# A change to a kernel

A Trainium2 kernel in raw Bass. Each change is traced through the code before it is run; then its result is given, and at the end why.

## The inputs

From the reference program:

~~~python
D_MODEL = 1024
BATCH = 1
SEQ = 256
DEPTH = 1
HEAD_DIM = 64
N_HEADS_FOX = 8
N_HEADS_DIL = 8
D_FOX = N_HEADS_FOX * HEAD_DIM
D_DIL = N_HEADS_DIL * HEAD_DIM
D_MIX = D_FOX + D_DIL
D_PROJ = 3 * D_FOX + 3 * D_DIL + N_HEADS_FOX
DIL_PATTERNS = ((128, 1), (512, 4), (2048, 16))
BLOCK = 128
ROPE_THETA = 10000.0
N_GROUPS = 4
EXPERTS_PER_GROUP = 8
N_EXPERTS = N_GROUPS * EXPERTS_PER_GROUP
TOP_K_INNER = 2
D_EXPERT = 512
EPS = 1e-6
NEG = -1e30
FORGET_BIAS_INIT = 3.0
CHUNK = 64
MIX_WIDTH = D_MODEL
LRU_WIDTH = MIX_WIDTH // 2
LRU_BLOCKS = 8
LRU_BLOCK = LRU_WIDTH // LRU_BLOCKS
CONV_WIDTH = 4
LRU_C = 8.0
ATT_WIDTH = MIX_WIDTH - LRU_WIDTH
ATT_HEADS = 8
ATT_HEAD_DIM = ATT_WIDTH // ATT_HEADS
LEFT_CHUNKS = 8
BAND_CHUNKS = LEFT_CHUNKS + 1
REL_CLIP = 128
MEM_LEN = 256
MEM_HEADS = 4
MEM_HEAD_DIM = D_MODEL // MEM_HEADS
PEER_HEADS = 8
N_KEYS = 128
N_EXPERTS_2 = N_KEYS * N_KEYS
PEER_TOPK = 16
PEER_KEY_DIM = 128
PEER_QUERY_DIM = 2 * PEER_KEY_DIM
PEER_BLOCK = 128
def setup_inputs(seed=0):
    out = dict(first_inputs(seed))
    for name, value in second_inputs(seed + 1).items():
        if name != "x":
            out[name + "_2"] = value
    return out
def setup_inputs(seed=0):
    import zlib
    import numpy as np
    out = dict(_drawn_inputs(seed))
    spreads = {}
    factors = {'q_norm_fox': 3.856,
     'k_norm_fox': 2.754,
     'k_norm_dil': 3.004,
     'b_router_group': 8.0,
     'b_router_expert': 4.252,
     'norm_mix_2': 2.795,
     'conv_b_2': 3.351,
     'gate_a_b_2': 8.0,
     'gate_x_b_2': 8.0,
     'norm_grp_a_2': 4.079,
     'norm_grp_b_2': 4.422,
     'norm_cross_2': 8.0,
     'norm_mem_2': 8.0,
     'norm_ffn_2': 23.165,
     'norm_final_2': 7.89}
    for name, (base, spread) in spreads.items():
        noise = np.random.default_rng([zlib.crc32(name.encode()), seed]).standard_normal(out[name].shape)
        drawn = base * np.exp(spread * noise) if base else spread * noise
        out[name] = __import__('jax').numpy.asarray(drawn.astype(out[name].dtype))
    for name, factor in factors.items():
        out[name] = (out[name] * factor).astype(out[name].dtype)
    return out
~~~

## The kernel

This version passes the check below. Parts that the changes do not touch are left out, as marked.

~~~python
import math
import numpy as np
import concourse.bass as bass
from concourse import mybir
F32 = mybir.dt.float32
FR = mybir.dt.float32r
U32 = mybir.dt.uint32
I32 = mybir.dt.int32
ALU = mybir.AluOpType
ACT = mybir.ActivationFunctionType
AX = mybir.AxisListType.X
EPS = 1e-6
NEG = -1e30
P = 128
D = 1024
CAP = 64
NPACK = 142
SHARE = 1536
SPARSE = 64
# ... lines 20 to 25 stand in the diff
CHUNKS = {name: (x, y) for name, x, y in TURNS}
BY_CHUNK = ("outf", "outd", "outa", "memo")
TURN_BANK = {"mem": (4, 5, 4, 5), "memo": (0, 2, 1, 3)}
HT_AT = {"outd": 4}
RSTDS = ["mix", "mem", "qk1", "qk0", "outd", "outf", "ffn", "mix2", "outl", "outa", "cross", "ffn2", "final"]
GROUPS = ["outd", "outf", "outa"]
AHEAD = 3
UNITS = [dict(j=j, b=b, g=g) for j in (1, 0, 2) for b in (1, 0) for g in (0, 1)]
UNITS += [dict(j=3, b=b, g=g) for g in (0, 1) for b in (0, 1)]
PLACES = [0, 1, 0, 1, 0, 1, 0, 1, 0, 1, 2, 3, 0, 1, 0, 1]
IN_ORDER = (3, 4, 5, 0, 1, 2)
BEATS1 = {
    1: [("narrow", 0)], 2: [("narrowt", 0)], 3: [("gains", 0)], 4: [("qksq", 2)], 5: [("memsum", 0), ("rope", 0)], 7: [("qksq", 3), ("memroot", 0)],
    8: [("qkroot", 1), ("rope", 1)], 9: [("qkscale", 1)], 12: [("qkturn", 1)],
    13: [("soft", 0), ("memnorm", 0), ("S", 0), ("E", 0)], 14: [("S", 1), ("E", 1)], 15: [("R", 0), ("C", 0)],
    16: [("R", 1), ("C", 1), ("P", 0), ("M", 0), ("soft", 1), ("qksq", 0)], 17: [("P", 1), ("M", 1), ("soft", 2)],
    18: [("S", 2), ("S", 3), ("E", 2), ("E", 3), ("forget", 0)], 20: [("R", 2), ("R", 3), ("C", 2), ("C", 3), ("qksq", 1), ("memturn", 0)],
    21: [("P", 2), ("P", 3), ("qkroot", 0), ("M", 2), ("M", 3), ("memturn", 4)],
    22: [("qkscale", 0), ("outdturn", 0)], 23: [("group", 0)], 24: [("qkturn", 0)], 25: [("S", 4), ("S", 5), ("E", 4), ("E", 5)], 27: [("R", 4), ("C", 4)],
    28: [("R", 5), ("C", 5), ("P", 4)], 29: [("P", 5), ("M", 4), ("M", 5)], 30: [("S", 6), ("S", 7), ("E", 6)],
    32: [("E", 7), ("R", 6), ("R", 7), ("C", 6), ("C", 7)], 33: [("P", 6), ("P", 7), ("M", 6), ("M", 7)],
    34: [("outfturn", 0), ("group", 1)],
}
BEATS2 = {
    2: [("rows", 0)], 4: [("conv", 0)], 5: [("conv", 1)], 7: [("conv", 2)], 8: [("conv", 3)], 9: [("gates", 0), ("gates", 1)],
    10: [("lru", 0)], 11: [("lru", 1)], 13: [("S", 8), ("E", 8), ("S", 9), ("E", 9)], 15: [("lru", 2)],
    16: [("R", 8), ("R", 9), ("gelu", 0), ("C", 8), ("C", 9), ("lru", 3)],
    17: [("hssq", 0), ("S", 10), ("S", 11), ("E", 10), ("E", 11), ("hssplit", 0)], 18: [("lrusum", 0)], 19: [("R", 10), ("C", 10)],
    20: [("R", 11), ("C", 11), ("P", 8), ("P", 9), ("M", 8), ("M", 9)], 21: [("P", 10), ("P", 11), ("M", 10), ("M", 11)],
    22: [("outaturn", 0)],
}
BEATSM = {0: [("MS", 12), ("MS", 13)], 1: [("ME", 12), ("ME", 13), ("MR", 12), ("MR", 13)], 2: [("MC", 12), ("MC", 13)]}
BEATS3 = {1: [("rows", 1)], 2: [("peernorm", 0)], 6: [("peerturn", 0)]}
# ... lines 59 to 84 left out
def signals(nc):
    s = Names()
    one = nc.alloc_semaphore
# ... lines 88 to 93 left out
    s.land = [one(f"tile_landed{i}") for i in range(14)]
    s.used, s.hi, s.lo_v, s.lo_g = one("tile_used"), one("tile_hi"), one("tile_lo_dve"), one("tile_lo_pool")
# ... lines 96 to 122 left out
    s.r_in, s.r_exp, s.r_share, s.r_turned, s.r_keys = (
        one("route_in"), one("route_exp"), one("route_share"), one("route_turned"), one("route_keys"))
    s.ng, s.e_a, s.e_v, s.e_g = one("neg_gates"), one("one_hots_act"), one("one_hots_dve"), one("one_hots_pool")
    s.ghot, s.weighed = one("gate_maps"), one("weighed")
    s.lists, s.moved, s.acts_kept = one("sparse_lists"), one("sparse_moved"), [one(f"acts_kept{i}") for i in range(2)]
    s.rows = [one(f"rows_landed{i}") for i in range(RING)]
    s.picked = [one(f"acts_picked{i}") for i in range(4)]
    s.summed, s.fold, s.half, s.parts, s.joint = one("row_summed"), one("fold"), one("half_out"), one("part_sums"), one("joint")
    s.w_hi, s.w_lo, s.y_sq, s.y_out = one("w_hi"), one("w_lo"), one("y_sums"), one("y_out")
    s.own_v, s.own_a = one("dve_own"), one("act_own")
    return s
def buffers(nc):
    m = Names()
    sb = lambda name, shape, dt=F32: nc.alloc_sbuf_tensor(name, shape, dt)
    twins = {}
    def twin(name, shape, piece=None):
        t = sb(name, shape)
        row = math.prod(shape[1:])
        piece = piece or row
        start = nc.sbuf_base - 4 * row
        twins[name] = piece, [nc.alloc_sbuf_tensor_at(f"{name}_parts{i}", [P, piece], FR, offset=start + 4 * piece * i)
                              for i in range(row // piece)]
        return t
    def fr(x):
        piece, names = twins[x.tensor.name]
        (_, rows), *rest = x.ap
        assert rows == P
        return bass.AP(names[x.offset // piece], x.offset % piece, [[piece, P], *rest])
    m.fr = fr
    m.BIG = BIG = twin("big", [P, 32768], 8192)
    m.FIX = FIX = twin("fix", [P, 5, 2048])
    m.ACTS, m.DS = ACTS, DS = BIG[:, 0:16384], BIG[:, 24576:32768]
    m.X = twin("x", [P, 2, D])
# ... lines 156 to 161 stand in the diff
    m.tig = sb("tig", [P, 768])
    m.tri = m.tig[:, 0:512].rearrange("p (b k) -> p b k", b=2)
    m.small = small = sb("small", [P, 952])
    m.ti = nc.alloc_sbuf_tensor("ti", [P, 16], U32)
    m.flag = nc.alloc_sbuf_tensor("flag", [1, 1], I32)
    m.PS = nc.alloc_psum_tensor("ps", [P, 8, 512], F32)
    at = [0]
    def sm(n):
        at[0] += n
        return small[:, at[0] - n:at[0]]
    m.g_mix, m.g_out, m.g_ffn, m.g_mix2, m.g_cross, m.g_mem, m.g_ffn2, m.g_grp = (sm(8) for _ in range(8))
    m.gq, m.gk, m.bf, m.br, cw, m.cb, m.gab, m.gxb, m.lam = (sm(n) for n in (1, 1, 8, 36, 16, 4, 4, 4, 4))
    m.cw = cw.rearrange("p (c w) -> p c w", c=4)
    assert at[0] == NPACK
    m.PROJ = ACTS[:, 0:6144].rearrange("p (b n) -> p b n", b=2)
    m.QK = ACTS[:, 6144:10240].rearrange("p (j c t) -> p j c t", j=4, c=4)
    m.PB = [ACTS[:, o:o + 1024] for o in (10240, 11264)]
    m.PT = [ACTS[:, o:o + 1024] for o in (12288, 13312)]
    for x in (m.HH, m.HL):
        m.PB.append(x[:, 0:4, :].rearrange("p k t -> p (k t)"))
        m.PT.append(x[:, 4:8, :].rearrange("p k t -> p (k t)"))
    m.MEM = DS[:, 6144:8192].rearrange("p (b n) -> p b n", b=2)
    m.MEMN = m.PROJ[:, :, 1536:2560]
    m.MT = [fr(DS[:, o:o + 2048]).rearrange("p (k t) -> p k t", k=8) for o in (4096, 6144)]
    m.MF = ACTS[:, 14336:14848].rearrange("p (b k) -> p b k", b=2)
    m.MD = ACTS[:, 14848:15360].rearrange("p (b k) -> p b k", b=2)
    m.ROPE = ACTS[:, 15360:15488].rearrange("p (s b f) -> p s b f", s=2, b=2)
    m.GDIL = ACTS[:, 15488:15616].rearrange("p (s d) -> p s d", s=2)
    m.WS = ACTS[:, 15616:15968]
    m.CT = ACTS[:, 15968:16224]
    m.GROWS = ACTS[:, 512:640]
    m.TAB = ACTS[:, 12288:12800].rearrange("p (w b s f) -> p w b s f", w=4, b=2, s=2)
    m.RT = [ACTS[:, 10240 + 512 * i:10752 + 512 * i].rearrange("p (b h f) -> p b h f", b=2, h=8) for i in range(4)]
# ... lines 195 to 211 left out
    m.XSH = ACTS[:, 14336:16384].rearrange("p (b n) -> p b n", b=2)
# ... lines 213 to 223 left out
    two = lambda o, n: [ACTS[:, o + n * i:o + n * i + n] for i in range(2)]
    m.XGS = [x.rearrange("p (g k s) -> p g k s", g=2, k=8) for x in two(0, 2048)]
    m.SDS = [x.rearrange("p (b e s) -> p b e s", b=2, e=8) for x in two(8192, 1024)]
    m.SCS = [x.rearrange("p (g t) -> p g t", g=4) for x in two(12288, 1024)]
# ... lines 228 to 232 left out
    R = lambda i: ACTS[:, 1024 * i:1024 * i + 1024].rearrange("p (c t) -> p c t", c=4)
    m.XR, m.XC, m.GT, m.RR, m.II, m.AA, m.BB, m.HS, m.QT, m.KT = (R(i) for i in range(10))
    m.VT = ACTS[:, 10240:11264].rearrange("p (b n) -> p b n", b=2)
    m.PB2 = [ACTS[:, o:o + 1024] for o in (11264, 12288)] + [DS[:, o:o + 512] for o in (7168, 7680)]
    m.PT2 = [ACTS[:, o:o + 1024] for o in (13312, 14336)] + [DS[:, o:o + 512] for o in (0, 512)]
    m.GW = ACTS[:, 15360:15872].rearrange("p (s c j) -> p s c j", s=2, c=4)
# ... lines 239 to 241 left out
    m.SCR = ACTS[:, 15872:16384]
    m.SQ2 = ACTS[:, 11264:13312].rearrange("p (b n) -> p b n", b=2)
# ... lines 244 to 247 left out
    m.QM = ACTS[:, 6144:8192].rearrange("p (c t) -> p c t", c=8)
    m.PM = [ACTS[:, o:o + 1024] for o in (8192, 10240)]
    m.PTM = [ACTS[:, o:o + 1024] for o in (9216, 11264)]
    m.HT2 = m.MT
    m.HTL = (fr(m.XR), fr(m.RR))
    m.DG2 = ACTS[:, 0:256].rearrange("p (b t) -> p b t", b=2)
    m.ROW2 = ACTS[:, 256:512]
    m.Y6 = m.Y[:, :, :].rearrange("p b (j h i d) -> p b j i h d", j=2, h=4, i=2)
    m.QP = DS[:, 0:4096].rearrange("p (j t) -> p j t", j=16)
    m.SC = DS[:, 4096:8192].rearrange("p (b j n) -> p b j n", b=2, j=16)
    m.W = BIG[:, 0:128 * DENSE].rearrange("p (n t) -> p n t", n=128)
    m.keys = tuple(m.tig[:, DENSE * i:DENSE * i + DENSE] for i in range(3))
    lists = m.tig[:, 3 * DENSE:768]
    m.lists = lists.rearrange("p (x k) -> p x k", x=3)
    m.vix, m.aix, m.sg = lists[:, 0:64].bitcast(U32), lists[:, 64:128].bitcast(U32), lists[:, 128:192]
    m.ROWS = [DS[:, 1024 + 1024 * i:2048 + 1024 * i] for i in range(RING)]
    yf = m.Y[:, :, :].rearrange("p b n -> p (b n)")
    part = lambda o, n: yf[:, o:o + n]
    m.r_v, m.r_ixf, m.r_tv, m.r_pa, m.r_pb = part(0, 256), part(256, 256), part(512, 128), part(640, 128), part(768, 128)
    m.r_i1, m.r_i2, m.r_gg, m.r_ix = part(896, 128), part(1024, 128), part(1152, 128), part(1280, 256).bitcast(U32)
    m.r_hs = sm(8)
    m.S2 = DS[:, 0:2048].rearrange("p (j n) -> p j n", j=16)
    m.CAND = DS[:, 0:2048].rearrange("p (h n) -> p h n", h=8)
    m.TMP = DS[:, 2048:4096]
    m.L3 = m.TMP[:, 0:384].rearrange("p (x k) -> p x k", x=3)
    m.LI = [m.TMP[:, 384 + 128 * i:512 + 128 * i] for i in range(4)]
    m.tcol = sm(1)
    EB = [x[:, :, :].rearrange("p k t -> p (k t)") for x in (m.HH, m.HL)]
    m.E1 = [EB[i // 2][:, 1024 * (i % 2):1024 * (i % 2) + 512] for i in range(4)]
    m.E2 = [EB[i // 2][:, 1024 * (i % 2) + 512:1024 * (i % 2) + 1024] for i in range(4)]
    m.NG = yf[:, 1536:1536 + DENSE]
    m.ST = [yf[:, 1792 + 128 * i:1920 + 128 * i].rearrange("p (n t) -> p n t", n=2) for i in range(2)]
    m.SQS = [[yf[:, 256 * j + 128 * i:256 * j + 128 * i + 128] for i in range(2)] for j in range(2)]
    m.XB = EB[0].rearrange("p (b n) -> p b n", b=2)
    m.gf = EB[1][:, 0:1024]
    m.WP = [DS[:, 0:768], yf[:, 0:768], yf[:, 768:1536]]
# ... lines 284 to 289 stand in the diff
    def tile_by_chunk(w, h, n0):
        return 2048, w.rearrange("(k p) n -> p k n", p=P)[:, 4 * h:4 * h + 4, n0:n0 + 512]
    def product(w, *starts):
        return [tile(w, h, n0) for n0 in starts for h in range(2)]
    def whole(src):
        return [(2048, src[:, 2048 * h:2048 * h + 2048]) for h in range(2)]
    t = Names()
    plan, split = [], []
    def add(name, tiles, halves=True):
        first[name] = len(plan)
        if halves:
# ... lines 301 to 306 stand in the diff
    add("w_outd", [tile_by_chunk(w_out, 1, n0) for n0 in (0, 512)])
    add("w_km0", product(w_kv, 0))
    add("w_vm0", product(w_kv, 1024))
    add("w_outf", [tile_by_chunk(w_out, 0, n0) for n0 in (0, 512)])
    add("w_km1", product(w_kv, 512))
    n_first = len(split)
    first["moe"] = len(plan)
# ... lines 314 to 320 stand in the diff
    add("w_k2", product(w_in2, 1536))
    add("w_gate", product(w_in2, 512))
    add("w_v2", product(w_in2, 2048))
    add("w_outl", [tile_by_chunk(w_out2, 0, n0) for n0 in (0, 512)])
    add("w_outa", [tile_by_chunk(w_out2, 1, n0) for n0 in (0, 512)])
    add("w_qm", product(a["w_q_mem_2"][0], 0, 512))
    add("w_om", [tile_by_chunk(a["w_o_mem_2"][0], h, n0) for h in range(2) for n0 in (0, 512)])
    add("w_query", product(a["w_query_2"][0], 0, 512, 1024, 1536))
    add("sub_keys", [(2048, a["sub_keys_2"])], False)
    last_tile, late = len(plan) - 1, len(split)
    four = [11, 12, 5, 6]
    of_high = lambda n: four[(n if n < n_first else n - n_first) % 4]
    ends = list(range(len(plan)))
    held = {x: [split[n] for n in range(n_first) if of_high(n) == x] for x in four}
    opens = {9: first["w_vm0"], 10: first["w_vm0"], 15: first["w_vm0"], 13: first["w_outf"] + 1, 14: first["w_outf"] + 1}
    slot = []
    for i in range(len(plan)):
        if first["moe"] <= i < first["moe"] + 3:
# ... lines 339 to 347 stand in the diff
    slot += [order[i % 3] for i in range(64)]
# ... lines 349 to 355 stand in the diff
                    default=None) for i in range(len(plan))]
    t.cut = min(i for i, k in enumerate(t.before) if k is not None and k >= first["w_lru"])
# ... lines 358 to 365 stand in the diff
    xf = m.X[:, :, :].rearrange("p b n -> p (b n)")
    t.n_first, t.late = n_first, late
    where = [of_high(n) for n in range(late)]
    t.high = [t.place[x] for x in where]
    two = four[:2]
    t.high_before = []
    for n in range(late):
        same = [k for k in range(n) if where[k] == where[n]]
        t.high_before.append(split[same[-1]] if same else None)
        if same and same[-1] < n_first <= n:
            t.high_before[n] = max(k for k in range(len(plan) - 128) if slot[k] == where[n])
    last = [max(n for n in range(late) if where[n] == x) for x in two]
    ring = sorted((0, 1), key=lambda x: last[x])
    t.high += [(xf, t.place[two[ring[0]]], t.place[two[ring[1]]])[(n - late) % 3] for n in range(late, t.n_split)]
    t.high_before += ["kept", split[last[ring[0]]], split[last[ring[1]]]] + [split[n - 3] for n in range(late + 3, t.n_split)]
    no_pe = {first["sub_keys"]}
    t.used, n = [], 0
# ... lines 383 to 388 stand in the diff
    four, all_a = ([(4 + c, e) for c in range(4)] for e in "va")
    both = lambda bank: [(bank, "a"), (bank + 1, "a")]
    every = [(f"in{x}", both(4 + 2 * (i % 2))) for i, x in enumerate(IN_ORDER)]
    every += [("outd0", add[1]), ("outd1", add[0]), ("km0", all_a), ("vm0", both(4)), ("outf0", add[0]), ("outf1", add[1]), ("km1", all_a)]
    every += [("vm1", both(4))]
    every += [("xlru", four), ("q", four), ("k", four), ("gate", four), ("v", both(4))]
    every += [(f"{x}{i}", add[i]) for x in ("outl", "outa") for i in range(2)]
    every += [("qm0", four), ("qm1", four)] + [(f"om{i}", add[i]) for i in range(2)] + [(f"qp{i}", four) for i in range(4)]
    counts, left, before, after = {"v": 0, "a": 0}, {}, {}, {}
    for name, banks in every:
        before[name] = {bank: left.get(bank) for bank, _ in banks}
        for bank, eng in banks:
            counts[eng] += 1
            left[bank] = (eng, counts[eng])
        after[name] = (counts["v"], counts["a"])
    return before, after
def w_tile(m, i):
    two = m.fr(m.WP[i % 3]).rearrange("p (c x) -> p x c", x=2)
    return m.W[:, 2 * i:2 * i + 2, :].rearrange("p n t -> p (n t)"), two[:, 0, :], two[:, 1, :]
def blocks_before(u):
    n = [x["b"] + 1 for x in UNITS[:u]]
    return sum(n), sum(k - 1 for k in n)
def pe_pass3(pe, o, l, r, first, last):
    pe.matmul(o, l[0], r[0], start=first, stop=False)
    pe.matmul(o, l[0], r[1], start=False, stop=False)
    return pe.matmul(o, l[1], r[0], start=False, stop=last)
def turned(event, k):
    return TURN0[event] + (k - CHUNKS[event][0]) // 2 + 1
def turn_bank(event, k):
    return TURN_BANK.get(event, range(4))[(k - CHUNKS[event][0]) // 2]
def chunk(event, x, k):
    return x[:, k * P:(k + 1) * P] if event in BY_CHUNK else x.rearrange("p (c k) -> p k c", k=8)[:, k, :]
def pe_turn(pe, m, s, xs, event, some=None):
# ... lines 422 to 433 left out
def pe_halves(pe, m, s, t, tile):
# ... lines 435 to 437 left out
    return m.fr(t.high[n]), m.fr(t.place[t.slot[tile]])
def pe_tokens(pe, m, s, t, tile, h, b, bank, left, ht, event, alone=False, early=False):
    n = t.split[tile]
    hi, lo = m.fr(t.high[n]), m.fr(t.place[t.slot[tile]])
    if early and b == 0:
# ... lines 443 to 454 left out
        ins.then_inc(s.used, 1)
# ... lines 456 to 466 left out
    ins.then_inc(s.used, 1)
def pe_features(pe, m, s, t, tile, h, cs, left, ht, event):
    n = t.split[tile]
    hi, lo = m.fr(t.high[n]), m.fr(t.place[t.slot[tile]])
# ... lines 471 to 481 left out
    ins.then_inc(s.used, 1)
# ... lines 483 to 488 left out
def pe_turn_narrow(pe, m, s, n, place, at, bank):
    pe.wait_ge(s.narrow_c, at + 1)
    for b in range(2):
        ins = pe.transpose(m.PS[:, bank, b * n:b * n + n], place[0:n, b * P:(b + 1) * P], m.ident[0:n, 0:n])
# ... lines 493 to 515 left out
    first = lambda i: i % 2 == 0 if u < 10 else i == 0
# ... lines 517 to 519 left out
            for g in range(2):
                o = 64 * g
                pe.matmul(S[g][:, i, 0:K], m.SEL[o:o + 8, 2 * i + g, :], m.CT[o:o + 8, 0:K], start=first(i), stop=False,
                          skip_group_check=True)
    for i in range(4):
        for g in range(2):
            o = 64 * g
            ins = pe.matmul(S[g][:, i, 0:K], qt[o:o + 64, i, b * P:(b + 1) * P], kt[o:o + 64, i, 0:K],
                            start=j != 0 and first(i), stop=True, skip_group_check=True)
            if i == 3:
                ins.then_inc(s.att_s, 1)
def pe_turn_probs(pe, m, s, u):
    b, b0 = UNITS[u]["b"], mix_bank(u)
    pb = unit_places(m, u)[0][:, 0:4 * P * (b + 1)].rearrange("p (h k) -> p h k", h=4)
    pe.wait_ge(s.att_e, u + 1)
    for kb in range(b + 1):
        for i in range(4):
            ins = pe.transpose(m.PS[:, b0 + kb, i * P:(i + 1) * P], pb[:, i, kb * P:(kb + 1) * P], m.ident)
        ins.then_inc(s.att_r, 1)
def pe_mix(pe, m, s, u):
    b, g, b0 = UNITS[u]["b"], UNITS[u]["g"], mix_bank(u)
    pt = unit_places(m, u)[1][:, 0:512 * (b + 1)].rearrange("p (b n) -> p b n", n=512)
    v = unit_inputs(m, u)[2]
    pe.wait_ge(s.att_tv, u + 1)
    if b:
        pe.wait_ge(s.att_ta, blocks_before(u + 1)[1])
    for i in range(4):
        for kb in range(b + 1):
            ins = pe.matmul(m.PS[:, b0, i * 64:(i + 1) * 64], pt[:, kb, i * P:(i + 1) * P], v(kb, 2 * i + g),
                            start=(kb == 0), stop=(kb == b))
    ins.then_inc(s.att_p, 1)
def pe_pair(pe, m, s, t, tile, lhs, banks_of, view, k_of, gathered=None):
    for h in range(2):
# ... lines 553 to 559 stand in the diff
            for bank, c0 in banks_of:
                for i, x in enumerate(two):
                    ins = pe.matmul(m.PS[64 * i:64 * i + 64, bank, :], lhs(h * k_of // 2 + k, i),
                                    view(t.place[t.slot[x]])[:, k, c0:c0 + 512],
                                    start=(h + k == 0), stop=(h == 1 and k == k_of // 2 - 1), skip_group_check=True)
        ins.then_inc(s.used, 4)
def gather_bank(n, x):
    return 6 + x % 2 if n or x < 2 else x % 2
def pe_gather(pe, m, s, n, x):
    if n == 0 and x == 0:
        pe.wait_ge(s.xs_lo, 1)
        pe.wait_ge(s.xs_lo_v, 1)
    if n % 2 == 0 and x == 0:
        pe.wait_ge(s.sd, n // 2 + 1)
    bank = gather_bank(n, x)
    for k in (2 * x, 2 * x + 1):
        for b in range(2):
            r = m.fr(m.SDS[n // 2 % 2][:, b, 4 * (n % 2):4 * (n % 2) + 4].rearrange("p e s -> p (e s)"))
            for i, y in enumerate((m.XSH, m.Y)):
                ins = pe.matmul(m.PS[:, bank, 256 * (k % 2):256 * (k % 2) + 256],
                                m.fr(m.by_row(y[:, b, :])[:, k, :]), r,
                                start=(b + i == 0), stop=(b + i == 2))
    ins.then_inc(s.g_mm, 1)
def gate_bank(q, c):
    return 5 if q else 2 + c
def pe_slot_gates(pe, m, s, q):
    pe.wait_ge(s.sd, q + 1)
    for g in range(4):
        for b in range(2):
            ins = pe.matmul(m.PS[:, 5 if q else 1, 2 * g:2 * g + 2],
                            m.fr(m.SDS[q % 2][:, b, 2 * g:2 * g + 2].rearrange("p e s -> p (e s)")).bitcast(F32),
                            m.CB[:, b, 8 * q + 2 * g:8 * q + 2 * g + 2], start=(b == 0), stop=(b == 1))
    ins.then_inc(s.gs_mm, 1)
# ... lines 593 to 608 left out
        b, half = x // 2, x % 2
# ... lines 610 to 650 left out
def pe_product(pe, m, s, t, name, tile, bank0, before, ht, event, beat, at):
    for h in range(2):
        for b in range(2):
            pe_tokens(pe, m, s, t, tile + h, h, b, bank0 + b, before[name][bank0 + b], ht, event, early=(tile + h == 0))
# ... lines 655 to 658 left out
def pe_half_out(pe, m, s, t, name, tile, half, before, event, beat, at):
    for i in range(2):
        for b in range(2):
            bank = out_banks(name)[i] + b
            pe_tokens(pe, m, s, t, tile + i, half, b, bank, before[f"{name}{i}"][bank],
# ... lines 664 to 666 left out
def tensor_first(nc, m, s, t, before, after):
# ... lines 668 to 741 left out
    for i, x in enumerate(IN_ORDER):
        if x == 2:
            pe.wait_ge(s.cum, 1)
        pe_product(pe, m, s, t, f"in{x}", f["w_in"] + 2 * i, 4 + 2 * (i % 2), before, m.HT, "mix", beat, 4 * i)
    def from_mem(name, tile, at, beat):
        for h in range(2):
            for half in range(2):
                pe_features(pe, m, s, t, tile + h, h, (2 * half, 2 * half + 1), before[name], m.MT, "mem")
                beat(at + 2 * h + half)
    pe_half_out(pe, m, s, t, "outd", f["w_outd"], 1, before, "outd", beat, 24)
    from_mem("km0", f["w_km0"], 28, beat)
    pe_product(pe, m, s, t, "vm0", f["w_vm0"], 4, before, m.MT, "mem", beat, 32)
    pe_half_out(pe, m, s, t, "outf", f["w_outf"], 0, before, "outf", beat, 36)
# ... lines 755 to 772 left out
    for g in range(16):
# ... lines 774 to 776 left out
        tile = t.first["moe"] + 12 * g
# ... lines 778 to 821 left out
def tensor_second(nc, m, s, t, before, after):
    pe = nc.tensor
    f = t.first
    for h in range(2):
# ... lines 826 to 828 left out
        for b in range(2):
            pe_tokens(pe, m, s, t, f["w_vm1"] + h, h, b, 4 + b, before["vm1"][4 + b], m.MT, "mem", early=(h == 0))
# ... lines 831 to 892 left out
    def features(name, tile, ht, event, at=None, beats=BEATS2):
        for h in range(2):
            for half in range(2):
                pe_features(pe, m, s, t, tile + h, h, (2 * half, 2 * half + 1), before[name], ht, event)
# ... lines 897 to 902 left out
    pe_product(pe, m, s, t, "v", f["w_v2"], 4, before, m.HT, "mix2", beat, 16)
    pe.wait_ge(s.hs_lo, 1)
    pe_half_out(pe, m, s, t, "outl", f["w_outl"], 0, before, None, beat, 20)
    pe_half_out(pe, m, s, t, "outa", f["w_outa"], 1, before, "outa", beat, None)
# ... lines 907 to 910 left out
    def om(h, i, b):
        pe_tokens(pe, m, s, t, f["w_om"] + 2 * h + i, h, b, (6, 4)[i] + b, before[f"om{i}"][(6, 4)[i] + b], m.HT, "memo")
# ... lines 913 to 937 left out
    SK = t.place[t.slot[tile]].rearrange("p (j n) -> p j n", j=16)
    pe.wait_ge(s.land[t.landing[tile]], 16 * t.turn[tile])
# ... lines 940 to 947 left out
    for i in range(64):
# ... lines 949 to 960 left out
        ins.then_inc(s.used, 2)
        for what, b, _ in ROUTING.get(i, ()):
            if what == "share":
# ... lines 964 to 966 left out
                for n, src in enumerate((m.r_i1, m.r_i2, m.r_gg)):
                    ins = pe.transpose(m.PS[:, 6, n * P:(n + 1) * P], src, m.ident)
# ... lines 969 to 979 left out
    def joint():
        pe.wait_ge(s.fold, 1)
        pe.wait_ge(s.parts, 2)
        for half in range(2):
# ... lines 984 to 986 left out
        ins.then_inc(s.joint, 1)
    for i in range(64):
        n = t.split[f["expert_v"] + i]
        v = [m.fr(t.high[n]), m.fr(t.place[t.slot[f["expert_v"] + i]])]
# ... lines 991 to 1012 left out
        if i == 63:
            ins.then_inc(s.half, 1)
            second_block((0,), ((0, 0), (0, 1), (1, 0))).then_inc(s.used, 1)
            joint()
            second_block((1,), ((0, 0), (0, 1), (1, 0))).then_inc(s.used, 1)
        else:
            second_block((0, 1), ((1, 0),) if i == 0 else ((0, 0), (0, 1), (1, 0))).then_inc(s.used, 2)
def share_of(t, n):
    return SHARE if n < t.split[t.first["expert_v"]] else 2048
def lo_share(m, t, n):
    tile = t.tile_of[n]
    return t.place[t.slot[tile]], t.high[n]
def dve_low(nc, m, s, t, n):
    x, hi = lo_share(m, t, n)
    end = share_of(t, n)
    nc.vector.wait_ge(s.hi, n + 1)
    nc.vector.tensor_tensor(m.fr(x[:, 0:end]), x[:, 0:end], m.fr(hi[:, 0:end]).bitcast(F32), ALU.subtract).then_inc(s.lo_v, 1)
# ... lines 1030 to 1074 left out
def dve_narrow(nc, m, s, v, n, place, at, bank, rstd, bias, dst):
    ve = nc.vector
    ve.wait_ge(s.narrow, at + 1)
    ve.tensor_copy(place[0:n, :], m.PS[0:n, bank, 0:256]).then_inc(s.narrow_c, 1)
    if rstd is not None:
        dve_narrow_add(nc, m, s, v, n, at, rstd, bias, dst)
def dve_narrow_add(nc, m, s, v, n, at, rstd, bias, dst):
    ve = nc.vector
    ve.wait_ge(s.narrow_t, at + 1)
    v.step(ve.scalar_tensor_tensor(dst(0), m.PS[:, 1, 0:n], rstd[:, 0:1], bias, ALU.mult, ALU.add))
    ve.scalar_tensor_tensor(dst(1), m.PS[:, 1, n:2 * n], rstd[:, 1:2], bias, ALU.mult, ALU.add).then_inc(s.narrow_o, 1)
# ... lines 1086 to 1142 left out
    for w, (sc, half) in enumerate(((0, 0), (1, 1), (0, 1), (1, 0))):
# ... lines 1144 to 1153 left out
    for i, (half, w) in enumerate(((x1, 0), (x2, 1), (x2, 2), (x1, 3))):
# ... lines 1155 to 1158 left out
def vector_first(nc, m, s, t, before, after, settled):
# ... lines 1160 to 1177 left out
    def beat(i):
        for what, u in BEATS1.get(i, ()):
# ... lines 1180 to 1218 left out
            elif what == "qkturn":
                o = 1 - u
                for i2 in range(2):
                    ve.wait_ge(s.qk_t, 4 * o + 2 * i2 + 1)
                    dst = m.QK[:, 2 * u + i2, 0:2, :].rearrange("p c t -> p (c t)")
                    ve.tensor_scalar(dst, m.PS[:, 2 * i2, :], 1.0 if u else (m.gq, m.gk)[i2], None, ALU.mult).then_inc(s.qk_v, 1)
# ... lines 1225 to 1259 left out
    settled.append(v.n)
# ... lines 1261 to 1264 left out
def dve_half_out(nc, m, s, t, name, tile, rstd, beat, at):
    ve = nc.vector
    dve_know(nc, s, name)
    for i in range(2):
# ... lines 1269 to 1271 left out
        wanted = (name != "outd" or i == 0) and (n < t.n_first or tile > t.first["moe"]) and n < t.late
        if wanted and (name != "outa" or i == 0):
            dve_low(nc, m, s, t, n)
        for b in range(2):
# ... lines 1276 to 1278 left out
            ve.wait_ge(s.used, t.used[tile + i] - 1 + b)
# ... lines 1280 to 1282 left out
def dve_add(nc, m, s, t, i, last):
    ve = nc.vector
    for b in range(2):
        xb = m.X[:, b, 512 * i:512 * i + 512]
        ve.wait_ge(s.used, t.used[last] - 1 + b)
# ... lines 1288 to 1381 left out
def dve_slot_gates(nc, m, s, q):
    nc.vector.wait_ge(s.gs_mm, q + 1)
    for i in range(2):
        two = m.PS[64 * i:64 * i + 64, 5 if q else 1, 0:8].rearrange("p (g e) -> p e g", e=2)
        ins = nc.vector.tensor_copy(m.GS[64 * i:64 * i + 64, 4 * q:4 * q + 4], two[:, i, :])
    ins.then_inc(s.gs, 1)
def dve_gather(nc, m, s, t, n, x):
    if n >= 2 and x == 0:
        nc.vector.wait_ge(s.used, t.used[t.first["moe"] + 12 * (2 * n - 3) + 7])
    nc.vector.wait_ge(s.g_mm, 4 * n + x + 1)
    for k in (2 * x, 2 * x + 1):
        src = m.PS[:, gather_bank(n, x), 256 * (k % 2):256 * (k % 2) + 256].rearrange("p (g s) -> p g s", g=2)
        ins = nc.vector.tensor_scalar(m.XGS[n % 2][:, :, k, :], src, m.g_ffn[:, k:k + 1], None, ALU.mult)
# ... lines 1395 to 1400 left out
def dve_experts(nc, m, s, t, v):
    ve = nc.vector
    for g in range(16):
        q, tile = g // 4, t.first["moe"] + 12 * g
# ... lines 1405 to 1422 left out
        ve.wait_ge(s.used, t.used[tile + 7])
# ... lines 1424 to 1439 left out
        ve.wait_ge(s.used, t.used[tile + 11])
        ve.wait_ge(s.gs, q + 1)
        for half in range(2):
# ... lines 1443 to 1451 left out
        for half in range(2):
# ... lines 1453 to 1455 left out
def vector_second(nc, m, s, t, before, after, own):
# ... lines 1457 to 1573 left out
    def features(name, tile, dst, scale, row=None, at=None, beats=BEATS2):
        for h in range(2):
            if at is not None:
                beat(at + 2 * h, beats)
            if h:
                if row is not None:
                    ve.wait_ge(s.row, 1 if row is m.ROW else 2)
                for c in range(4):
                    ve.wait_ge(s.used, t.used[tile + 1] - (1 if c < 2 else 0))
# ... lines 1583 to 1586 left out
                    if row is None:
                        ve.tensor_scalar(dst[:, c, :], m.PS[:, 4 + c, 0:256], scale, None, ALU.mult).then_inc(s.out_v, 1)
                    else:
                        ve.scalar_tensor_tensor(dst[:, c, :], m.PS[:, 4 + c, 0:256], scale, row, ALU.mult, ALU.mult).then_inc(s.out_v, 1)
# ... lines 1591 to 1630 left out
    first = t.split[f["expert_u"]]
# ... lines 1632 to 1645 left out
    for q in range(DENSE // 4):
        if q >= 4:
            ve.wait_ge(s.ghot, q - 3)
        else:
            ve.wait_ge(s.used, t.used[f["expert_v"] - 1])
# ... lines 1651 to 1696 left out
    ve.wait_ge(s.used, t.used[-1] - 1)
    add(1, 0)
    ve.wait_ge(s.joint, 1)
    add(0, 0)
    add(0, 1)
    ve.wait_ge(s.used, t.used[-1])
# ... lines 1703 to 1708 left out
def dve_route(nc, m, s, v, what, b, n):
# ... lines 1710 to 1780 left out
    elif what == "keys":
        ve.wait_ge(s.r_turned, b + 1)
        n, to = ((SPARSE, 0), (0, P - SPARSE))[b]
        for i, dst in enumerate(m.keys):
            ins = ve.tensor_copy(dst[:, to:to + P - n], m.PS[:, 6, i * P + n:(i + 1) * P])
        ins.then_inc(s.r_keys, 1)
    elif what == "sparse":
# ... lines 1788 to 1790 left out
        u, quad, sums, place = (h(x) for x in m.LI)
# ... lines 1792 to 1798 left out
        v.step(ve.tensor_scalar(place, i2, 64.0, m.tcol[0:SPARSE, 0:1], ALU.mult, ALU.add))
        v.settle()
        v.step(ve.scalar_tensor_tensor(sums, quad, 508.0, i2, ALU.mult, ALU.add))
        v.step(ve.scalar_tensor_tensor(place, i1, 8192.0, place, ALU.mult, ALU.add))
        v.settle()
        v.step(ve.scalar_tensor_tensor(sums, i1, 4.0, sums, ALU.mult, ALU.add))
        v.step(ve.tensor_copy(row.bitcast(U32), place))
# ... lines 1806 to 1808 left out
def act_high(nc, m, s, t, n):
    tile = t.tile_of[n]
    slot, before = t.slot[tile], t.high_before[n]
    nc.scalar.wait_ge(s.land[t.landing[tile]], 16 * t.turn[tile])
    if before == "kept":
        nc.scalar.wait_ge(s.kept, 16)
    elif before is not None:
        nc.scalar.wait_ge(s.used, t.used[before])
    nc.scalar.activation(m.fr(t.high[n]), t.place[slot], ACT.Copy).then_inc(s.hi, 1)
def act_root(nc, m, s, o, name, out, src, scale=1.0):
    assert RSTDS[o.rstd] == name
    o.rstd += 1
    nc.scalar.activation(out, src, ACT.Sqrt, scale=scale, bias=m.eps).then_inc(s.norm_root, 1)
def act_sums(nc, m, s, o, name, src, scratch, ss):
    for b in range(2):
        o.step(nc.scalar.activation(scratch[:, b, :], src[:, b, :], ACT.Square, scale=1.0 / 32, accum_out=ss[:, b:b + 1]))
# ... lines 1825 to 1860 left out
def scalar_first(nc, a, m, s, t, before, after, kvkeep, settled):
# ... lines 1862 to 1881 left out
    def beat(i):
        for what, u in BEATS1.get(i, ()):
# ... lines 1884 to 1914 left out
            elif what == "qkturn":
                n = 1 - u
                for i2 in range(2):
                    ac.wait_ge(s.qk_t, 4 * n + 2 * i2 + 2)
                    dst = m.QK[:, 2 * u + i2, 2:4, :].rearrange("p c t -> p (c t)")
                    ac.activation(dst, m.PS[:, 2 * i2 + 1, :], ACT.Copy, scale=1.0 if u else (m.gq, m.gk)[i2]).then_inc(s.qk_a, 1)
# ... lines 1921 to 1926 left out
    def leave(tile, bank, dst, b, scale=1.0):
        ac.wait_ge(s.used, t.used[tile + 1] - 1 + b)
        ac.activation(dst, m.PS[:, bank + b, :], ACT.Copy, scale=scale).then_inc(s.out_a, 1)
    def leave_features(tile, dst, cs=range(4)):
        for c in cs:
            ac.wait_ge(s.used, t.used[tile + 1] - (1 if c < 2 else 0))
            ac.activation(dst[:, c, :], m.PS[:, 4 + c, 0:256], ACT.Copy).then_inc(s.out_a, 1)
# ... lines 1934 to 1993 left out
    def gathered(n, x):
        if n >= 2 and x == 1:
            ac.wait_ge(s.used, t.used[f["moe"] + 12 * (2 * n - 3) + 7])
        ac.wait_ge(s.g_mm, 4 * n + x + 1)
        for k in (2 * x, 2 * x + 1):
            src = m.PS[:, gather_bank(n, x), 256 * (k % 2):256 * (k % 2) + 256].rearrange("p (g s) -> p g s", g=2)
            ins = ac.activation(m.XGS[n % 2][:, :, k, :], src, ACT.Copy, scale=m.g_ffn[:, k:k + 1])
# ... lines 2001 to 2008 left out
    for g in range(16):
        q, tile = g // 4, f["moe"] + 12 * g
# ... lines 2011 to 2018 left out
        ac.wait_ge(s.used, t.used[tile + 3])
# ... lines 2020 to 2028 left out
        ac.wait_ge(s.used, t.used[tile + 11])
# ... lines 2030 to 2032 left out
        for half in range(2):
# ... lines 2034 to 2037 left out
    settled.append(o.n)
def scalar_second(nc, a, m, s, t, before, after, own):
# ... lines 2040 to 2047 left out
    for b in range(2):
        ac.wait_ge(s.used, t.used[f["w_vm1"] + 1] - 1 + b)
# ... lines 2050 to 2134 left out
    for b in range(2):
        ac.wait_ge(s.used, t.used[f["w_v2"] + 1] - 1 + b)
# ... lines 2137 to 2167 left out
    first = t.split[f["expert_u"]]
    for i in range(64):
# ... lines 2170 to 2178 left out
        ac.wait_ge(s.used, t.used[f["expert_u"] + i])
        if i >= 2:
            ac.wait_ge(s.acts_kept[i % 2], 16 * (i // 2))
        src = m.PS[:, 4 + i % 2, :].rearrange("p (n t) -> p n t", n=2)
        ac.activation(m.ST[i % 2], src[:, :, 0:SPARSE], ACT.Gelu_apprx_tanh)
        ac.activation(m.W[:, 2 * i:2 * i + 2, :], src[:, :, SPARSE:256], ACT.Gelu_apprx_tanh).then_inc(s.act, 1)
# ... lines 2185 to 2203 left out
    def w_high(i):
        if i >= 3:
            ac.wait_ge(s.used, t.used[f["expert_v"] + i - 3])
# ... lines 2207 to 2241 left out
def gpsimd_second(nc, a, m, s, t, actkeep):
    po = nc.gpsimd
    first = t.split[t.first["expert_u"]]
    po.wait_ge(s.joined, 1)
    for n in range(t.n_first + 3, first + 53):
        pool_low(nc, m, s, t, n)
    table = a["expert_v_2"].rearrange("i p (j n) -> (i p j) n", j=4)
    def fetch(k):
        po.indirect_dma_start(m.ROWS[k % RING], None, table,
                              bass.IndirectOffsetOnAxis(m.vix[:, k:k + 1], 0)).then_inc(s.rows[k % RING], 16)
    po.wait_ge(s.r_keys, 2)
    po.wait_ge(s.moved, 32)
    for k in range(RING):
        fetch(k)
    for n in range(first + 53, first + 64):
        pool_low(nc, m, s, t, n)
    I2T, GTT = m.keys[1:]
    for q in range(DENSE // 4):
        if q >= 4:
            po.wait_ge(s.ghot, q - 3)
        else:
            po.wait_ge(s.used, t.used[t.first["expert_v"] - 1])
        for x in (2,) if q % 2 else (2, 3):
            tt = 4 * q + x
            ins = po.tensor_scalar(m.E2[q % 4][:, x * P:(x + 1) * P], m.iota, I2T[:, tt:tt + 1], GTT[:, tt:tt + 1],
                                   ALU.is_equal, ALU.mult)
        ins.then_inc(s.e_g, 1)
    acts = actkeep.rearrange("p (n o) -> (p n) o", o=1)
    po.wait_ge(s.acts_kept[0], 512)
    po.wait_ge(s.acts_kept[1], 512)
    def pick(k):
        po.indirect_dma_start(m.pk[:, k:k + 1], None, acts,
                              bass.IndirectOffsetOnAxis(m.aix[:, k:k + 1], 0)).then_inc(s.picked[k // 4 % 4], 16)
    for k in range(8):
        pick(k)
    for k in range(RING, SPARSE):
        po.wait_ge(s.summed, k - RING + 1)
        fetch(k)
# ... lines 2280 to 2285 stand in the diff
        dst = dst.rearrange("p (k n) -> p k n", k=4)
    if t.before[i] is not None:
        nc.sync.wait_ge(s.used, t.used[t.before[i]])
    elif t.slot[i] in (7, 8):
        nc.sync.wait_ge(s.r_keys, 2)
    elif t.slot[i] in (9, 10, 15, 16, 17):
        nc.sync.wait_ge(s.att_p, 8)
    elif t.slot[i] == 18:
        nc.sync.wait_ge(s.kv_kept, 16)
    elif t.slot[i] in (13, 14):
        nc.sync.wait_ge(s.narrow, 2)
        if t.landing[i] == 7:
            nc.sync.wait_ge(s.land[7], 48)
    nc.sync.dma_start(dst, src).then_inc(s.land[t.landing[i]], 16)
def sync_first(nc, a, m, s, t):
    sy = nc.sync
    for b in range(2):
        sy.dma_start(m.X[:, b, :], a["x"][0, b * P:(b + 1) * P, :]).then_inc(s.x_in, 16)
    for i in range(2):
        sync_tile(nc, m, s, t, i)
    sy.dma_start(m.ACTS[:, 14336:15968], a["pack_acts"]).then_inc(s.acts_in, 16)
    sy.dma_start(m.tri, a["c_tri"]).then_inc(s.acts_in, 16)
    for o in (0, 64):
        sy.dma_start(m.DS[o:o + 8, 3072:4096], a["c_sel"].rearrange("h a q -> h (a q)")).then_inc(s.acts_in, 16)
    for i in range(2, 5):
        sync_tile(nc, m, s, t, i)
    for b in range(2):
        sy.dma_start(m.MEM[:, b, :], a["mem_2"][0, b * P:(b + 1) * P, :]).then_inc(s.mem_in, 16)
    for i, c0 in enumerate((8, 56)):
        sy.dma_start(m.GROWS[8 * i:8 * i + 8, :].rearrange("k (a b) -> k a b", a=16),
                     a["pack"][:, c0:c0 + 8].rearrange("(k a) b -> k a b", a=16)).then_inc(s.gains_in, 16)
    for i in range(5, t.cut):
        sync_tile(nc, m, s, t, i)
def sync_second(nc, a, m, s, t, out, kvkeep, actkeep):
    sy = nc.sync
    sy.wait_ge(s.joined, 1)
    for i in range(t.cut, len(t.plan)):
# ... lines 2323 to 2327 left out
        if i == t.first["w_gate"]:
            sy.wait_ge(s.used, t.used[t.first["w_vm1"] + 1])
            sy.dma_start(m.BIAS[0], a["bias_2"][:, 0:1024]).then_inc(s.bias_in, 16)
            sy.dma_start(m.BIAS[1], a["bias_2"][:, 1024:3072]).then_inc(s.bias_in, 16)
        if i == t.first["w_qm"]:
            sy.wait_ge(s.att_p, 12)
            sy.wait_ge(s.kv_kept, 32)
            for dst, src in ((m.DS[:, 0:1024], kvkeep[:, 0:1024]), (m.VM[:, :, 0:512], kvkeep[:, 1024:2048].rearrange("p (b n) -> p b n", b=2)),
                             (m.DS[:, 1024:2048], kvkeep[:, 2048:3072])):
                sy.dma_start(dst, src).then_inc(s.kv_in, 16)
# ... lines 2338 to 2342 left out
def overflow(nc, a, m, s, t, value):
    ACTS = m.ACTS
    WG, WU, WD = (ACTS[:, 4096 * i:4096 * i + 4096] for i in range(3))
    wg, wu = (w.rearrange("p (k n) -> p k n", k=8) for w in (WG, WU))
    wd = WD.rearrange("p (c n) -> p c n", c=4)
    HU = ACTS[:, 12288:13312].rearrange("p (c t) -> p c t", c=4)
    XN = m.HH[:, :, :].rearrange("p k t -> p (k t)").rearrange("p (b n) -> p b n", b=2)
    HT = m.HL
    last = t.used[t.first["moe"] + 191]
# ... lines 2352 to 2380 left out
    def body_scalar():
        ac = nc.scalar
        ac.wait_ge(s.used, last)
        for e in range(32):
            if e:
                ac.wait_ge(s.ov_t, per_t * e)
            for dst, n, k in ((WG, "w_gate", 8), (WU, "w_up", 8), (WD, "w_down", 4)):
                ac.dma_start(dst, a[n][0, e].rearrange("(p k) n -> p (k n)", k=k)).then_inc(s.ov_in, 16)
# ... lines 2389 to 2391 left out
    def body_vector():
        ve = nc.vector
        ve.wait_ge(s.used, last)
# ... lines 2395 to 2423 left out
def program(nc, a, out):
    s, m = signals(nc), buffers(nc)
    t = weight_tiles(a, m)
    before, after = product_banks()
    own_a, own_v = [], []
    kvkeep = nc.dram_tensor("kvkeep", (P, 3072), F32, kind="Internal").ap()
    firsts = (tensor_first(nc, m, s, t, before, after), scalar_first(nc, a, m, s, t, before, after, kvkeep, own_a),
              vector_first(nc, m, s, t, before, after, own_v))
    sync_first(nc, a, m, s, t)
    gpsimd_first(nc, m, s, t)
    for first in firsts:
        next(first)
    surplus = nc.values_load(m.flag[0:1, 0:1], (mybir.EngineType.PE, mybir.EngineType.Activation, mybir.EngineType.DVE), min_val=0, max_val=8192)
    for first in firsts:
        next(first)
    overflow(nc, a, m, s, t, surplus)
    for first in firsts:
# ... lines 2441 to 2443 left out
    scalar_second(nc, a, m, s, t, before, after, own_a[0])
    tensor_second(nc, m, s, t, before, after)
    vector_second(nc, m, s, t, before, after, own_v[0])
# ... lines 2447 to 2507 left out
def kernel(**inputs):
# ... lines 2509 to 2511 left out
    arrays = _laid_out({k: np.asarray(v) for k, v in inputs.items()})
    aps, send = {}, {}
    for name, v in arrays.items():
        send[f"in_{name}"] = v
        aps[name] = nc.dram_tensor(f"in_{name}", v.shape, mybir.dt.from_np(v.dtype), kind="ExternalInput").ap()
# ... lines 2517 to 2520 left out
~~~

## The check

Each version is built for the chip and then run in the instruction-level simulator with its race detector on. The run must end, and the outputs must be finite and agree with the reference within bounds. A version can fail by a data race, a semaphore race, a deadlock, NaN or inf, wrong values, a read of memory that it has not written, or a refusal by the build. The simulator fills memory that was never written with NaN and refuses most reads of bytes that still belong to an earlier tile. The race detector takes semaphore waits and drains, with what follows from them, as order. Queue order serves between TensorE's matmuls and transposes, except in the row-tile case below; on another engine it does not order a compute instruction's write after an earlier compute instruction's read, whatever the distance. It also counts as data races, when nothing orders them, two engines on one PSUM bank and 32-partition quadrant, reads included; two matmuls from different row tiles of one tiling mode into one bank and quadrant; and two Pool instructions in which different Q7 cores both read or both write the same 16 partitions, the cores being counted from each operand's start partition. A wait on an engine's compute instruction covers its earlier compute instructions. Most reads of SBUF or PSUM bytes last written under another tensor's name are refused, padding included.

## Change 1, to the kernel above

~~~diff
--- before.py
+++ after.py
@@ -20,6 +20,8 @@
 DENSE = 192
 RING = 3
 MOE_PLACES = (0, 1, 2, 3, 4, 5, 6, 9, 10, 11, 12, 13, 14, 15)
+MOE_PAIRS = ((0, 1), (2, 11), (3, 4), (5, 6), (9, 10), (13, 14), (12, 15))
+WHOLE = range(6, 46)
 TURNS = [("mix", 0, 8), ("mem", 0, 8), ("outd", 4, 8), ("outf", 0, 4), ("ffn", 0, 8), ("mix2", 0, 8), ("outa", 4, 8),
          ("cross", 0, 8), ("memo", 0, 8), ("ffn2", 0, 8), ("peer", 0, 8)]
 TURN0 = {name: sum((y - x) // 2 for _, x, y in TURNS[:n]) for n, (name, _, _) in enumerate(TURNS)}
@@ -156,6 +158,7 @@
     m.HH = twin("hh", [P, 8, 256])
     m.HL = twin("hl", [P, 8, 256])
     m.HT = (fr(m.HH[:, :, :]), fr(m.HL[:, :, :]))
+    m.HX = nc.alloc_sbuf_tensor_at("hx", [P, 4096], F32, offset=nc.sbuf_base - 4 * 4096)
     m.Y = twin("y", [P, 2, D])
     ii = sb("ii", [P, 2, P])
     m.ii, m.ident, m.iota = ii, ii[:, 0, :], ii[:, 1, :]
@@ -284,6 +287,8 @@
     m.F = [EB[1][:, 1024 + 64 * i:1088 + 64 * i] for i in range(2)]
     m.PARTS = m.ROWS[0:2]
     return m
+def whole_matrices(first, i):
+    return (i - first["moe"]) // 4 in WHOLE
 def weight_tiles(a, m):
     def tile(w, h, n0):
         return 2048, w.rearrange("(p k) n -> p k n", k=8)[:, 4 * h:4 * h + 4, n0:n0 + 512]
@@ -301,6 +306,7 @@
             split.extend(range(len(plan), len(plan) + len(tiles)))
         plan.extend(tiles)
     first = t.first = {}
+    matrices = {}
     w_in, w_out, w_in2, w_out2 = a["w_in"][0], a["w_out"][0], a["w_in_2"][0], a["w_out_2"][0]
     w_kv = a["w_kv_mem_2"][0]
     add("w_in", product(w_in, *[512 * i for i in IN_ORDER]))
@@ -314,7 +320,8 @@
     for e in range(0, 32, 2):
         for w, k in (("w_gate", 8), ("w_up", 8), ("w_down", 4)):
             one, two = (whole(a[w][0, i].rearrange("(p k) n -> p (k n)", k=k)) for i in (e, e + 1))
-            plan += [one[0], two[0], one[1], two[1]]
+            matrices.update({len(plan): (w, e), len(plan) + 2: (w, e + 1)})
+            plan += one + two if whole_matrices(first, len(plan)) else [one[0], two[0], one[1], two[1]]
     add("w_vm1", product(w_kv, 1536))
     add("w_lru", product(w_in2, 0))
     add("w_q2", product(w_in2, 1024))
@@ -339,9 +346,14 @@
             slot.append(16 + i - first["moe"])
             continue
         moe = first["moe"] <= i < first["w_vm1"]
+        if len(slot) > i:
+            continue
         free = (3, 4) if i == last_tile else MOE_PLACES if moe else range(5)
         end = lambda x: max([ends[k] for k in range(i) if slot[k] == x] + held.get(x, [])[-1:], default=opens.get(x, -1))
-        slot.append(min(free, key=end))
+        if moe and whole_matrices(first, i):
+            slot += min(MOE_PAIRS, key=lambda two: max(end(x) for x in two))
+        else:
+            slot.append(min(free, key=end))
     add("expert_u", [x for i in range(32) for x in whole(a["expert_u_2"][i])])
     add("expert_v", [x for i in range(32) for x in whole(a["expert_v_2"][i])])
     order = sorted(range(3), key=lambda x: max(k for k in range(last_tile) if slot[k] == x))
@@ -349,7 +361,12 @@
     slot += [(7, 8, order[1], order[2], order[0])[i % 5] for i in range(64)]
     t.plan, t.slot = plan, slot
     t.landing = [{13: 7, 14: 8, 15: 13, 16: 7, 17: 7, 18: 7}.get(x, x) for x in slot]
+    t.joint = [i for i in range(first["moe"], first["w_vm1"], 2) if whole_matrices(first, i) and (slot[i], slot[i + 1]) != (12, 15)]
+    for i in t.joint:
+        t.landing[i + 1] = None
     t.turn = [t.landing[:i + 1].count(t.landing[i]) for i in range(len(plan))]
+    for i in t.joint:
+        t.landing[i + 1], t.turn[i + 1] = t.landing[i], t.turn[i]
     for i in range(3):
         t.turn[first["moe"] + i] = 3
     t.before = [max([k for k in range(i) if slot[k] == slot[i]] + (held.get(slot[i], [])[-1:] if i < len(plan) - 128 else []),
@@ -358,8 +375,11 @@
     t.place = [m.FIX[:, i, :] for i in range(3)] + [m.BIG[:, 16384 + 2048 * i:18432 + 2048 * i] for i in range(4)]
     t.place += [m.DS[:, 4096:6144], m.DS[:, 6144:8192]]
     t.place += [m.ACTS[:, 4096:6144], m.ACTS[:, 6144:8192], m.FIX[:, 3, :], m.FIX[:, 4, :]]
-    t.place += [x[:, :, :].rearrange("p k t -> p (k t)") for x in (m.HH, m.HL)] + [m.ACTS[:, 10240:12288]]
+    t.place += [m.HX[:, 0:2048], m.HX[:, 2048:4096], m.ACTS[:, 10240:12288]]
     t.place += [m.ACTS[:, 2048:4096], m.ACTS[:, 12288:14336], m.DS[:, 0:2048]]
+    t.two_places = {0: m.FIX[:, 0:2, :], 2: m.FIX[:, 2:4, :], 3: m.BIG[:, 16384:20480], 5: m.BIG[:, 20480:24576],
+                    9: m.ACTS[:, 4096:8192], 13: m.HX[:, :]}
+    t.matrix = {i: a[w][0, e].rearrange("(p k) n -> p (k n)", p=P) for i, (w, e) in matrices.items()}
     t.split = {tile: n for n, tile in enumerate(split)}
     t.n_split = len(split)
     t.tile_of = split
@@ -383,6 +403,10 @@
     for i in range(len(plan)):
         n += 0 if i in no_pe else 2
         t.used.append(n)
+    for i in range(first["moe"], first["w_vm1"], 4):
+        if whole_matrices(first, i):
+            half, end = t.used[i + 1], t.used[i + 3]
+            t.used[i:i + 4] = [half, end, half, end]
     return t
 def product_banks():
     add = [[(6, "v"), (7, "v")], [(4, "v"), (5, "v")]]
@@ -553,7 +577,7 @@
         if gathered is not None:
             pe.wait_ge(s.g_v, 2 * gathered + h + 1)
             pe.wait_ge(s.g_a, 2 * gathered + h + 1)
-        two = (tile + 2 * h, tile + 2 * h + 1)
+        two = (tile + h, tile + 2 + h) if whole_matrices(t.first, tile) else (tile + 2 * h, tile + 2 * h + 1)
         for x in two:
             pe.wait_ge(s.land[t.landing[x]], 16 * t.turn[x])
         for k in range(k_of // 2):
@@ -2280,6 +2304,17 @@
         if k - RING + 8 < SPARSE:
             pick(k - RING + 8)
 def sync_tile(nc, m, s, t, i):
+    if i - 1 in t.joint:
+        return
+    if i in t.joint:
+        for k in t.before[i:i + 2]:
+            nc.sync.wait_ge(s.used, t.used[k])
+        dst = t.two_places[t.slot[i]]
+        src = t.matrix[i]
+        if len(dst.shape) == 3:
+            src = src.rearrange("p (h n) -> p h n", h=2)
+        nc.sync.dma_start(dst, src).then_inc(s.land[t.landing[i]], 16)
+        return
     n, src = t.plan[i]
     dst = t.place[t.slot[i]][:, 0:n]
     if len(src.shape) == 3:
~~~

### Trace

1. Hunks, with r = tile − first["moe"] and first["moe"] = 12+2+2+2+2+2 = 22.
 - `MOE_PAIRS`, `WHOLE`: seven slot pairs; groups 6 to 45, r = 24 to 183.
 - `m.HX`: new F32 name [128, 4096] over existing bytes.
 - `whole_matrices`, `matrices`: group test; map from plan index to matrix.
 - `plan`: whole groups ordered one0, one1, two0, two1.
 - Slot loop: whole groups take pairs.
 - `t.joint`, `landing`, `turn`: one `land` increment per joint pair.
 - `t.place` 13 and 14 move to `hx`; `two_places`, `matrix` added.
 - `t.used`: becomes [half, end, half, end] in whole groups.
 - `pe_pair`: tile choice per `h`.
 - `sync_tile`: one DMA for two slots, waits on `used`.

2. Does `hx` cover HH and HL? `twin` takes `nc.sbuf_base - 4 * row` as the start of the tensor just allocated. HH and HL are 8·256·4 = 8192 bytes each, allocated in succession. `sbuf_base - 16384` is the start of HH, so `HX[:, 0:2048]` is HH and `HX[:, 2048:4096]` is HL. No space is added.

3. Who writes `hx` before it is read? Slots 13 and 14 occur only in `MOE_PLACES` and `MOE_PAIRS`. Each read in `pe_pair` goes through `t.place[t.slot[x]]`, after `pe.wait_ge(s.land[...], 16 * t.turn[x])` for a DMA into `t.place` or `m.HX[:, :]`, all 2048 columns, under `hx`. Afterwards the bytes were already expert weights, useless to HT, XN, E1 or XB until rewritten; those writers are left out. Would `m.fr` meet `hx`, which has no twin? `m.fr(t.place[...])` is printed only for split tiles, and the expert tiles are not in `split`. `view` is defined in lines left out; the printed call passes `t.place` without `fr`.

4. Slots by hand. Tiles 0 to 21 cycle over slots 0 to 4. Ends at r = 3, as plan indices: slots 9, 10, 15 at 16; slot 2 at 17; 3 and 5 at 18; 4, 6, 13, 14 at 19; 0 and 11 at 20; 1 and 12 at 21. So r = 3 to 16 take 9, 10, 15, 2, 3, 5, 4, 6, 13, 14, 0, 11, 1, 12, and r = 17 to 23 take 9, 10, 15, 2, 3, 5, 4. Latest r per pair at r = 24: (13,14) 12, (0,1) 15, (9,10) 18, (12,15) 19, (2,11) 20, (5,6) 22, (3,4) 23. The pairs go in that order from r = 24 and cycle with period 7. The 80th pair, index 79, 79 mod 7 = 2, is (9,10) at r = 182, 183. Then r = 184 to 191 take 12, 15, 2, 11, 5, 6, 3, 4. `if len(slot) > i: continue` skips each odd r, keeping `slot` aligned with `plan`.

5. Can `t.used[k]` be indexed with `None` in the joint branch? All fourteen places hold a tile by r = 16, so `t.before` is an integer for every joint tile, the first of which is r = 24. The first-use waits (`att_p` 8, `narrow` 2, `land[7]` 48) are still issued on the single path, at r = 3, 4, 5, 11 and 12.

6. Are the joint destinations the right bytes? `FIX[:, 0:2]` is places 0, 1; `FIX[:, 2:4]` is place 2 and place 11 (`FIX[:, 3, :]`); `BIG[16384:20480]` is 3, 4; `BIG[20480:24576]` is 5, 6; `ACTS[4096:8192]` is 9, 10. Place 12 (`FIX[:, 4]`) and place 15 (`ACTS[10240:12288]`) are apart, and `!= (12, 15)` sends them down the single path. Sources: w_gate 1024×512 with `p=P` gives k = 8, 4096 columns; w_down 512×1024 gives k = 4, 4096 columns; both equal the layout `whole` halves. `matrices` records expert e at `len(plan)` and e+1 at `len(plan) + 2` before the append, matching `one + two`. F32 to F32 from the sync queue needs no cast.

7. Does PE take the right halves? With `tile` the group start, h = 0 reads `(tile, tile + 2)` = one0, two0, and h = 1 reads `(tile + 1, tile + 3)` = one1, two1. Index `i` still pairs expert e with PSUM partitions 0 to 63. The products are unchanged.

8. `used`. With base B before a group, `ins.then_inc(s.used, 4)` gives B+4 after h = 0 and B+8 after h = 1. The raw list is B+2, B+4, B+6, B+8, so half = B+4, end = B+8, and each tile gets the value of the `h` that reads it. The Trainium skill, "TensorE: Matmul & The Clock Gate", states that matmuls complete in program order, so that increment covers the earlier reads.
 - r = 24, slots 13, 14: waits on r = 11 (end of group 2) and r = 12 (B+2 of group 3, first met at B+4, after the h = 0 that reads it).
 - r = 38, slots 13, 14: waits on r = 24 (half) and r = 25 (end) of group 6.
 - r = 44, 45, slots 12, 15: single DMAs wait on r = 30 (half) and r = 31 (end) of group 7.
 - r = 184, slot 12: waits on r = 170, half of group 42, which read it at h = 0.
 - `w_vm1` takes slots 0, 1, waiting on r = 180 (half) and 181 (end).
 The other consumers use `tile + 3`, `+ 7`, `+ 11` and r = 191, all end values, unaltered. `high_before` takes the last tile of slots 11, 12, 5, 6: r = 187, 184, 188, 189, outside `WHOLE`.

9. `land` counts. `landing[i + 1] = None` during the count removes the second increment, and the copy gives both tiles one semaphore and turn. `land[7]`: r = 0 to 2 give 48, r = 11 is turn 4 (64), r = 24 turn 5 (80), r = 38 turn 6 (96). `land[8]`: r = 12 is turn 1, and the next is the first expert_v tile on slot 8, turn 2. `land[1]`, `land[11]` likewise skip the joint span in both count and increments. Two DMAs in flight on one semaphore? The Trainium skill, "DMA: Bandwidth & Descriptors", warns that early completions can then fill the count. The joint DMA on `land[7]` at r = 24 waits `used` of r = 11, which PE raised only after waiting for 64. Each later one waits on the previous tile of its first slot in the same way, so one DMA is in flight per semaphore.

10. Deadlock? A joint DMA waits on tiles seven pairs (14 tiles) back in steady state; in the first cycle r = 36 waits on r = 21 and 23, in group 5. Neither pair of a group waits on its own group, so PE can always reach the value. `t.cut`: five tiles from `w_vm1` fill slots 0 to 4, two more reuse those of `w_vm1`, and the cut stays at `w_vm1` + 7, past every joint tile.

11. Weighing. Shapes, halves, `used` values and landing turns agree on the first, middle and last trips, and no fault follows from the printed lines. The riskiest new access is the 4096-column write into `m.HX[:, :]` over two slots; `for k in t.before[i:i + 2]: nc.sync.wait_ge(s.used, t.used[k])` orders it after both readers, and the reads come under the same name. The version is expected to pass.

Verdict before the run: it passes the check (chance of passing: 85 in 100).

### Result

The version passed the check. It also gave the right result on a Trainium2 chip.

## Why change 1 passed

A near version read memory that it had not written, or went out of bounds:

~~~text
RuntimeError: Attempt to read data for sbuf tensor hh (id: 15) accessed memory that's potentially conflicting with
  - hx_57 (line 161, 
~~~

From that version to this one:

~~~diff
--- before.py
+++ after.py
@@ -376,5 +376,5 @@
     t.place += [m.DS[:, 4096:6144], m.DS[:, 6144:8192]]
     t.place += [m.ACTS[:, 4096:6144], m.ACTS[:, 6144:8192], m.FIX[:, 3, :], m.FIX[:, 4, :]]
-    t.place += [x[:, :, :].rearrange("p k t -> p (k t)") for x in (m.HH, m.HL)] + [m.ACTS[:, 10240:12288]]
+    t.place += [m.HX[:, 0:2048], m.HX[:, 2048:4096], m.ACTS[:, 10240:12288]]
     t.place += [m.ACTS[:, 2048:4096], m.ACTS[:, 12288:14336], m.DS[:, 0:2048]]
     t.two_places = {0: m.FIX[:, 0:2, :], 2: m.FIX[:, 2:4, :], 3: m.BIG[:, 16384:20480], 5: m.BIG[:, 20480:24576],
~~~

The weak spot is the joint load for slots 13 and 14. `t.two_places[13]` is `m.HX[:, :]`, so one DMA writes 4096 columns under the name `hx`, over the 2 × 8192 bytes per partition of HH and HL. `pe_pair` reads each half through `t.place[t.slot[x]]`.

The deciding rule is the check's: most reads of bytes last written under another tensor's name are refused. The message shows it at work.

The line that keeps it right is `t.place += [m.HX[:, 0:2048], m.HX[:, 2048:4096], m.ACTS[:, 10240:12288]]`, which puts writer and reader under one name. The near version kept `for x in (m.HH, m.HL)`, so it wrote `hx` and read `hh`, as the message says: a read of `hh` conflicting with `hx_57`. The read is likely the h = 0 matmul of group 6, whose first tile, 24 after `first["moe"]`, opens the first joint pair on slots 13 and 14.

That older line also stood in the kernel before the change. There `sync_tile` wrote through `t.place` itself, so both sides were `hh` for slot 13 and `hl` for slot 14. The near version addresses the same bytes; no chip run of it is shown.

Ordering holds through `for k in t.before[i:i + 2]`, which waits on `s.used` for both slots' last readers.

The trace in hindsight. Step 3 decided it: writes and reads of slots 13 and 14 both go under `hx`. Steps 4, 8, 9 and 10 recount correctly.

Step 2 inferred that HH and HL are adjacent from how `twin` uses `sbuf_base`; the message confirms that `hx` overlaps `hh`. Step 3 rested on left-out lines twice: `view`, and the later writers of HT, XN, E1 and XB. The pass settles that `view` accepts an `hx` slice and that no executed read of `hh` or `hl` of the kind that the check refuses met bytes last written as `hx`.

To carry over. When a change adds an alias tensor over existing SBUF bytes so that one DMA fills two slots, check that every table of places through which those slots are read is moved to the alias, and that the DMA waits on the last reader of both slots.
